# A change to a kernel

A Trainium2 kernel in raw Bass. Each change is traced through the code before it is run; then its result is given, and at the end why.

## The inputs

From the reference program:

~~~python
D_MODEL = 1024
BATCH = 1
SEQ = 2048
DEPTH = 2
DEC_BATCH = 1
DEC_SEQ = 64
PAST_LEN = 2048
CHUNK = 64
HEAD_DIM = 64
QBLK = 128
BRANCH_W = D_MODEL // 2
H_A = BRANCH_W // HEAD_DIM
A_BACK_CHUNKS = 8
A_WINDOW = A_BACK_CHUNKS * CHUNK
A_REL_CLIP = 128
H_B = BRANCH_W // HEAD_DIM
FORGET_BIAS_INIT = 4.0
H_C = BRANCH_W // HEAD_DIM
KV_C = max(1, H_C // 4)
C_WINDOW = 128
C_BACK_CHUNKS = C_WINDOW // CHUNK
H_D = BRANCH_W // HEAD_DIM
H_IDX = 4
D_IDX = 64
TOPK_MAX = 256
NUM_BUCKETS = 32
T5_MAX_DISTANCE = 128
NORM_EPS = 1e-6
NEG_INF = -1e30
N_AB = DEPTH - DEPTH // 2
N_CD = DEPTH // 2
D_A = H_A * HEAD_DIM
D_B = H_B * HEAD_DIM
D_C = H_C * HEAD_DIM
D_D = H_D * HEAD_DIM
D_MIX = D_A + D_B
AB_SIZES = (D_A, D_A, D_A, D_A, D_B, D_B, D_B, D_B, H_B)
CD_SIZES = (D_C, KV_C * HEAD_DIM, KV_C * HEAD_DIM, D_C, D_D, HEAD_DIM, HEAD_DIM, H_IDX * D_IDX, D_IDX, H_IDX, D_D)
P_AB = sum(AB_SIZES)
P_CD = sum(CD_SIZES)
kernel_name = 'hybrid_chunk_stream_encoder_step'
~~~

The reference program's inputs, by name, type and shape:

~~~text
x_prompt: float32 [1, 2048, 1024]
x_sample: float32 [1, 64, 1024]
cache_a_k: float32 [1, 1, 512, 8, 64]
cache_a_v: float32 [1, 1, 512, 8, 64]
cache_b_k: float32 [1, 1, 2048, 8, 64]
cache_b_v: float32 [1, 1, 2048, 8, 64]
cache_b_logf: float32 [1, 1, 2048, 8]
cache_c_k: float32 [1, 1, 128, 2, 64]
cache_c_v: float32 [1, 1, 128, 2, 64]
cache_d_k: float32 [1, 1, 2048, 64]
cache_d_v: float32 [1, 1, 2048, 64]
cache_d_idx: float32 [1, 1, 2048, 64]
norm_g: float32 [2, 1024]
w_in_ab: float32 [1, 1024, 4104]
b_forget: float32 [1, 8]
a_rel_table: float32 [1, 257, 8]
w_out_ab: float32 [1, 1024, 1024]
w_in_cd: float32 [1, 1024, 2756]
sinks_c: float32 [1, 8]
w_out_cd: float32 [1, 1024, 1024]
t5_table: float32 [32, 16]
final_g: float32 [1024]
~~~

## The kernel

This version passes the check below. Parts that the changes do not touch are left out, as marked.

~~~python
import numpy as np
import concourse.bass as bass
from concourse import mybir
from contextlib import ExitStack
F32 = mybir.dt.float32
BF16 = mybir.dt.bfloat16
F32R = mybir.dt.float32r
I32 = mybir.dt.int32
ALU = mybir.AluOpType
ACT = mybir.ActivationFunctionType
AX = mybir.AxisListType
P = 128
# ... lines 13 to 17 left out
ROWS = NB * P
HD = 64
# ... lines 20 to 61 left out
    def sem(name):
        sems.append(nc.alloc_semaphore(f"{prefix}_{name}"))
        return sems[-1]
    return sb, ps, sem
class BiasTiles:
# ... lines 67 to 130 left out
    def keep(self, dve, n):
# ... lines 132 to 137 left out
        elif k == 1:
# ... lines 139 to 142 left out
def first_norm(nc, d, h_hi, h_lo):
    with ExitStack() as st:
        sb, ps, sem = allocate(nc, st, "norm1")
# ... lines 146 to 155 left out
        ident = sb("ident", [P, P])
        pT = [ps(f"pT{k}") for k in range(4)]
        consts, squared, varied, rooted, scaled, fixed, turned, kept, rounded, split = (sem(n) for n in (
            "consts", "squared", "varied", "rooted", "scaled", "fixed", "turned", "kept", "rounded", "split"))
# ... lines 160 to 165 left out
        with nc.Block() as block:
            @block.sync
            def _(sp):
                tiles.load(sp)
                sp.dma_start(g[:], d.g1).then_inc(consts, 16)
                sp.dma_start(ident[:], d.ident).then_inc(consts, 16)
# ... lines 172 to 195 left out
            def _(pool):
                nc.gpsimd.memset(expo[:], -0.5).then_inc(fixed, 1)
                pool.wait_ge(fixed, 1)
                for b in range(NB):
# ... lines 200 to 202 left out
                    nc.gpsimd.tensor_tensor(x[b % NX][:], x[b % NX][:], rstd[:, b:b + 1].broadcast_to([P, D]), ALU.mult
                                            ).then_inc(scaled, 1)
            @block.tensor
            def _(pe):
                pe.wait_ge(consts, 32)
                for b in range(NB):
                    pe.wait_ge(scaled, b + 1)
                    for q in range(G):
# ... lines 211 to 213 left out
                        for k in range(CHUNK_TILES):
                            f = (q * CHUNK_TILES + k) * P
                            last = nc.tensor.transpose(pT[u % 4][:, k * P:(k + 1) * P], x[b % NX][:, f:f + P], ident[:])
# ... lines 217 to 220 left out
            def _(dve):
                def variance(b):
                    dve.wait_ge(squared, b + 1)
                    nc.vector.tensor_scalar(var[:, b:b + 1], ss[:, b:b + 1], 1.0 / D, EPS, ALU.mult, ALU.add
# ... lines 225 to 233 left out
                for b in range(NB):
# ... lines 235 to 238 left out
                    for q in range(G):
# ... lines 240 to 242 left out
                        nc.vector.tensor_tensor(h[b % 2][:, ks, :],
                                                pT[u % 4][:].rearrange("p (k n) -> p k n", k=CHUNK_TILES),
                                                g[:, ks].unsqueeze(2).broadcast_to([P, CHUNK_TILES, P]),
                                                ALU.mult).then_inc(kept, 1)
# ... lines 247 to 313 left out
def project_semaphores(sem, banks=2):
# ... lines 315 to 317 left out
def project_ab(nc, d, h_hi, h_lo):
    GW = BANK // 2
    PASSES, GROUPS = 2, 4 * HALF // GW
    with ExitStack() as st:
        sb, ps, sem = allocate(nc, st, "ab")
# ... lines 323 to 399 left out
        with nc.Block() as block:
# ... lines 401 to 479 left out
            def _(dve):
# ... lines 481 to 489 left out
                nc.vector.scalar_tensor_tensor(az[:], z[:], -1.0, z[:], ALU.mult, ALU.max).then_inc(chain, 1)
# ... lines 491 to 500 left out
HEADS = 8
# ... lines 502 to 504 left out
class KeyPlan:
    def __init__(self, caches):
# ... lines 507 to 511 left out
        for h, (kind, n_cache) in enumerate(zip(self.kinds, self.n_cache)):
            for first in range(0, NB, GROUP):
# ... lines 514 to 527 left out
                elif kind == "B":
                    pieces = [(t, max(0, t - first), GROUP - max(0, t - first)) for t in range(first + GROUP)]
                elif first == 0:
# ... lines 531 to 580 left out
        for t, i0, n, at in pieces:
# ... lines 582 to 592 left out
def attention_by_keys(nc, d, caches, q_src, k_src, v_src, ck_src, cv_src, out_dst):
    plan = KeyPlan(caches)
    NH, kinds, n_cache, WIDEST = 2 * HEADS, plan.kinds, plan.n_cache, max(caches.values())
# ... lines 596 to 598 left out
    AUX = HD + 4
    VW = HD + 1
    with ExitStack() as st:
        sb, ps, sem = allocate(nc, st, "attAB")
        pair = range(2)
        ident = sb("ident", [P, P])
# ... lines 605 to 612 left out
        q_b = [sb(f"q_b{j}", [AUX, ROWS], F32R) for j in pair]
        k_a = [sb(f"k_a{j}", [P, ROWS], F32R) for j in pair]
        k_b = [sb(f"k_b{j}", [AUX, ROWS], F32R) for j in pair]
        c_a = [sb(f"c_a{j}", [P, WIDEST * P], F32R) for j in pair]
        c_b = [sb(f"c_b{j}", [AUX, WIDEST * P], F32R) for j in pair]
        v = [sb(f"v{j}", [P, NB, VW]) for j in pair]
        v_c = [sb(f"v_c{j}", [P, WIDEST, VW]) for j in pair]
        only_q = sb("only_q", [AUX, 1])
        shown = sb("shown", [AUX, 1])
        ident_r = sb("ident_r", [P, P], F32R)
        NPT = 4
        pt = [sb(f"pt{k}", [P, BANK]) for k in range(NPT)]
        mx = [sb(f"mx{k}", [P, GROUP, 8]) for k in pair]
        nm = [sb(f"nm{k}", [P, GROUP, 1]) for k in pair]
        shift = [sb(f"shift{k}", [P, GROUP, FORGET], F32R) for k in pair]
        o_t = [sb(f"o_t{k}", [VW, BANK]) for k in pair]
        rs = [sb(f"rs{k}", [P, GROUP, 1]) for k in pair]
        o = [sb(f"o{k}", [P, NB, PAIR]) for k in pair]
        p_s = [ps(f"p_s{k}") for k in pair]
        p_t = [ps(f"p_t{k}") for k in range(3)]
        p_o = [ps(f"p_o{k}") for k in pair]
        p_x = ps("p_x")
        raw_in = [sem(f"raw_in{k}") for k in pair]
        forget_in = [sem(f"forget_in{k}") for k in pair]
        v_in = [sem(f"v_in{k}") for k in pair]
        (consts, fixed, ident_kept, rounded, copied, q_split, k_split, scored, s_free, negated, shifted, t_done, exped, valued, o_kept,
         turned, inverted, o_out, o_stored) = (sem(n) for n in (
            "consts", "fixed", "ident_kept", "rounded", "q_copied", "q_split", "k_split", "scored", "s_free", "negated", "shifted", "t_done",
            "exped", "valued", "o_kept", "turned", "inverted", "o_out", "o_stored"))
# ... lines 642 to 650 stand in the diff
            m = ITEMS * h + n
            if n == 2:
                sp.wait_ge(k_split, 2 * h + 1)
            elif n == 1 and h:
                sp.wait_ge(k_split, 2 * h)
            elif h:
                sp.wait_ge(q_split, h)
            src = (k_src, q_src, ck_src)[n](h)
            for half in (slice(0, HD), slice(HD, P)):
                if n == 2:
                    dst = raw[m % 2][half, 0:n_cache[h] * P]
                else:
                    dst = raw[m % 2][half, :].rearrange("p (r c) -> p r c", c=BANK)
                sp.dma_start(dst, src).then_inc(raw_in[m % 2], 16)
        def forget_loads(sp, h):
            j = h % 2
            sp.wait_ge(valued, plan.last_of_head[h - 2] + 1)
            g = h - HEADS
            for dst, src in ((k_b[j][FORGET:AUX, 0:SEQ], d.nf[0, :, g, 0:SEQ]),
                             (k_b[j][FORGET:AUX, SEQ:ROWS], d.nf[1, :, g, SEQ:ROWS]),
                             (c_b[j][FORGET:AUX, :], d.nf[1, :, g, 0:SEQ])):
# ... lines 672 to 676 left out
                sp.wait_ge(bias_turned, 2 * (h - 1))
            sp.dma_start(bias[j][:], d.bias_a[h]).then_inc(bias_in[j], 16)
        def value_loads(pool, h):
            j = h % 2
            if h >= 2:
                pool.wait_ge(valued, plan.last_of_head[h - 2] + 1)
            prompt, own = v_src(h)
            pool.dma_start(v[j][:, 0:LAST, 0:HD], prompt).then_inc(v_in[j], 16)
            pool.dma_start(v[j][:, LAST, 0:HD], own).then_inc(v_in[j], 16)
            pool.dma_start(v_c[j][:, 0:n_cache[h], 0:HD], cv_src(h)).then_inc(v_in[j], 16)
        def store(sp, p):
            sp.wait_ge(o_out, (2 * p + 2) * (NU // NH))
            sp.dma_start(out_dst(p), o[p % 2][:]).then_inc(o_stored, 16)
        def round_item(act, h, n):
            j, m = h % 2, ITEMS * h + n
            act.wait_ge(raw_in[m % 2], 32 * (m // 2 + 1))
            if h >= 2:
                act.wait_ge(valued, plan.last_of_head[h - 2] + 1)
            hi, w, scale = ((k_a, ROWS, 1.0), (q_a, ROWS, HD ** -0.5), (c_a, n_cache[h] * P, 1.0))[n]
# ... lines 696 to 701 stand in the diff
            dve.wait_ge(copied, h + 1)
            nc.vector.scalar_tensor_tensor(q_a[j][HD:P, :], raw[m % 2][HD:P, 0:ROWS], HD ** -0.5,
                                           q_a[j][HD:P, :].bitcast(F32), ALU.mult, ALU.subtract).then_inc(q_split, 1)
        def split_keys(pool, h, n):
            j, m = h % 2, ITEMS * h + n
            pool.wait_ge(rounded, m + 1)
            hi, lo, w = ((k_a, k_b, ROWS), None, (c_a, c_b, n_cache[h] * P))[n]
            nc.gpsimd.tensor_tensor(lo[j][0:HD, 0:w], raw[m % 2][0:HD, 0:w], hi[j][0:HD, 0:w].bitcast(F32), ALU.subtract
                                    ).then_inc(k_split, 1)
        def kind_of(c):
            return kinds[plan.units[plan.chunks[c][0]][0]]
        def bank_free(pe, g):
            if g >= 2:
                last = plan.order[g - 2]
                if isinstance(last, int):
                    pe.wait_ge(s_free, last + 1)
                elif last[0] == "row":
                    pe.wait_ge(row_kept, last[1] + 1)
                else:
                    pe.wait_ge(bias_kept, 2 * last[1] + last[2] + 1)
        with nc.Block() as block:
# ... lines 723 to 733 stand in the diff
                        if n == 1 and kinds[h] == "B":
                            forget_loads(sp, h)
                    if h % 2 == 1 and h >= 3:
                        store(sp, h // 2 - 1)
                store(sp, NH // 2 - 1)
                sp.wait_ge(o_stored, 16 * (NH // 2))
            @block.gpsimd
            def _(pool):
                for h in range(NH):
                    value_loads(pool, h)
                    split_keys(pool, h, 0)
                    split_keys(pool, h, 2)
                    if kinds[h] == "A":
                        j = h % 2
                        pool.wait_ge(bias_kept, 2 * h + 2)
                        at = BAND + 1
                        while at < len(BIAS_ORDER):
                            n = 1
                            while at + n < len(BIAS_ORDER) and BIAS_ORDER[at + n] == BIAS_ORDER[at] + n:
                                n += 1
                            first = BIAS_ORDER[at]
                            done = nc.gpsimd.tensor_copy(bias_t[j][:, at * P:(at + n) * P], bias_t[j][:, first * P:(first + n) * P])
                            at += n
                        done.then_inc(bias_laid, 1)
            @block.tensor
            def _(pe):
                def operands(h, b, t):
                    j = h % 2
                    if b < LAST or t == n_cache[h]:
                        k0 = t if b < LAST else LAST
                        return k_a[j], k_b[j], slice(k0 * P, (k0 + 1) * P)
                    return c_a[j], c_b[j], slice(t * P, (t + 1) * P)
                def maximum(m):
                    u, i, _, a, n = plan.maxima[m]
                    h, blocks = plan.units[u]
                    j, b, g = h % 2, blocks[i], plan.use[m]
# ... lines 770 to 775 stand in the diff
                            pe.wait_ge(forget_in[j], 16 * 3 * ((h - HEADS) // 2 + 1))
                    if b == LAST and a == 0:
                        pe.wait_ge(k_split, 2 * h + 2)
                    bank_free(pe, g)
                    tiles = b + 1 if b < LAST else n_cache[h] + 1
                    rows = slice(b * P, (b + 1) * P)
                    if b < LAST:
                        parts = [(0, k_a[j], k_b[j], a, n)]
                    else:
                        old = min(n, n_cache[h] - a)
                        parts = [(0, c_a[j], c_b[j], a, old)] if old > 0 else []
                        if a + n > n_cache[h]:
                            parts.append((n - 1, k_a[j], k_b[j], LAST, 1))
                    diagonal = kinds[h] == "B" and a + n == tiles
                    for x, (at, hi, lo, k0, w) in enumerate(parts):
                        out, ks = p_s[g % 2][:, at * P:(at + w) * P], slice(k0 * P, (k0 + w) * P)
                        nc.tensor.matmul(out, q_a[j][:, rows], hi[:, ks], start=(x == 0), stop=False)
                        done = nc.tensor.matmul(out, q_b[j][:, rows], lo[:, ks], start=False,
                                                stop=(x + 1 == len(parts) and not diagonal))
# ... lines 795 to 797 left out
                def shift_row(u):
# ... lines 799 to 801 left out
                    for i in range(len(blocks)):
                        done = nc.tensor.matmul(p_s[g % 2][0:FORGET, i * P:(i + 1) * P], shift[u % 2][:, i, :], ident_r[:],
                                                start=(i == 0), stop=(i + 1 == len(blocks)))
                    done.then_inc(row_turned, 1)
                def turn_bias(h):
                    j = h % 2
                    pe.wait_ge(bias_in[j], 16 * (h // 2 + 1))
                    for x, offsets in enumerate((range(0, 4), range(4, 5))):
                        g = plan.use["bias", h, x]
                        bank_free(pe, g)
                        for n, o in enumerate(offsets):
                            done = nc.tensor.transpose(p_s[g % 2][:, n * P:(n + 1) * P],
                                                       bias[j][:, (BAND - o) * P:(BAND - o + 1) * P], ident[:])
                        done.then_inc(bias_turned, 1)
                def scores(c):
# ... lines 817 to 823 left out
                    for x, (t, i0, n, at) in enumerate(pieces):
# ... lines 825 to 829 left out
                        done = nc.tensor.matmul(out, lo[:, ks], q_b[j][:, cols], start=False,
# ... lines 831 to 835 left out
                def values(c):
# ... lines 837 to 839 left out
                    if c == plan.chunks_of[u][0] and u >= 2:
                        pe.wait_ge(o_kept, u - 1)
                    if c == plan.first_of_head[h]:
                        pe.wait_ge(v_in[j], 16 * 3 * (h // 2 + 1))
                    pe.wait_ge(exped, c + 1)
                    for x, (t, i0, n, at) in enumerate(pieces):
                        if blocks[0] < LAST:
                            left = v[j][:, t, :]
                        else:
                            left = v_c[j][:, t, :] if t < n_cache[h] else v[j][:, LAST, :]
                        end = c == plan.chunks_of[u][-1] and x + 1 == len(pieces)
                        done = nc.tensor.matmul(p_o[u % 2][0:VW, i0 * P:(i0 + n) * P], left, pt[c % NPT][:, at * P:(at + n) * P],
                                                start=(c == plan.chunks_of[u][0] and x == 0), stop=end)
                    done.then_inc(valued, 1)
                def turn(u):
                    pe.wait_ge(o_kept, u + 1)
                    if u >= 1:
                        pe.wait_ge(o_out, u)
                    for i in range(len(plan.units[u][1])):
# ... lines 859 to 867 stand in the diff
                    if n:
                        shift_row(u - 1)
                shift_row(plan.early[-1])
                scores(0)
                scores(1)
                for c in range(NT):
                    if c + 2 < NT:
                        scores(c + 2)
                    for m in plan.max_at[c]:
                        maximum(m)
                    for u in plan.rows_at[c]:
                        shift_row(u)
                    for h in plan.bias_at[c]:
                        turn_bias(h)
                    values(c)
                    for u in plan.turn_at[c]:
                        turn(u)
                for u in plan.turn_at[NT] + plan.turn_at[NT + 1]:
                    turn(u)
            @block.scalar
            def _(act):
                def exponent(c):
                    w = plan.width[c]
                    act.wait_ge(t_done if kind_of(c) == "B" else t_biased, c + 1)
                    if c >= NPT:
                        act.wait_ge(valued, c - NPT + 1)
                    src = p_t[c % 3] if kind_of(c) == "B" else s_t[c % NST]
                    nc.scalar.activation(pt[c % NPT][:, 0:w], src[:, 0:w], ACT.Exp).then_inc(exped, 1)
                def keep_row(u):
                    h, blocks = plan.units[u]
                    g = plan.use["row", u]
                    w = len(blocks) * P
                    act.wait_ge(row_turned, u + 1)
                    nc.scalar.activation(q_b[h % 2][SHIFT:FORGET, blocks[0] * P:blocks[0] * P + w],
                                         p_s[g % 2][SHIFT:FORGET, 0:w], ACT.Copy).then_inc(row_kept, 1)
                def keep(u):
                    w = len(plan.units[u][1]) * P
                    act.wait_ge(valued, plan.chunks_of[u][-1] + 1)
# ... lines 906 to 911 stand in the diff
                    keep_row(u)
                for c in range(NT):
                    exponent(c)
                    for u in plan.rows_at[c]:
                        keep_row(u)
                    if c >= 1 and plan.chunks[c - 1][0] != plan.chunks[c][0]:
                        keep(plan.chunks[c - 1][0])
                    if c in places:
                        round_item(act, *places[c])
                keep(NU - 1)
            @block.vector
            def _(dve):
                def reduce(m):
                    u, i, nth, a, n = plan.maxima[m]
                    g = plan.use[m]
                    dve.wait_ge(scored, m + 1)
                    out, src = mx[u % 2][:, i, nth:nth + 1], p_s[g % 2][:, 0:n * P]
                    h, blocks = plan.units[u]
                    if kinds[h] == "B":
                        nc.vector.tensor_reduce(out, src, AX.X, ALU.max).then_inc(s_free, 1)
                    else:
                        b = blocks[i]
                        col = (a - b + BAND if b < LAST else a) * P
                        if m >= 2:
                            dve.wait_ge(s_free, m - 1)
                        if m == plan.max_of[plan.units_of[h][0]][0]:
                            dve.wait_ge(bias_in[h % 2], 16 * (h // 2 + 1))
                        nc.vector.tensor_tensor_reduce(
                            out=junk[m % 2][:, 0:n * P], in0=src, in1=bias[h % 2][:, col:col + n * P], scale=1.0, scalar=LOWEST,
                            op0=ALU.add, op1=ALU.max, accum_out=out).then_inc(s_free, 1)
                def negate(u):
                    n = len(plan.units[u][1])
                    nths = plan.maxima[plan.max_of[u][-1]][2] + 1
                    hi, lo = (shift[u % 2][:, 0:n, SHIFT + x:SHIFT + x + 1] for x in range(2))
                    dve.wait_ge(s_free, plan.max_of[u][-1] + 1)
                    nc.vector.tensor_reduce(nm[u % 2][:, 0:n, :], mx[u % 2][:, 0:n, 0:nths], AX.X, ALU.max, negate=True
                                            ).then_inc(negated, 1)
                    dve.wait_ge(negated, 2 * u + 1)
                    if u >= 2:
                        dve.wait_ge(row_turned, u - 1)
# ... lines 952 to 957 stand in the diff
                        g = plan.use["bias", h, x]
                        if h >= 2:
                            dve.wait_ge(bias_laid, h - 1)
                        dve.wait_ge(bias_turned, 2 * h + x + 1)
                        nc.vector.tensor_copy(bias_t[j][:, x * BANK:x * BANK + w], p_s[g % 2][:, 0:w]).then_inc(bias_kept, 1)
                def add_bias(c):
                    h = plan.units[plan.chunks[c][0]][0]
                    if c == plan.first_of_head[h]:
                        dve.wait_ge(bias_laid, h + 1)
                    if c >= NST:
                        dve.wait_ge(exped, c - NST + 1)
                    dve.wait_ge(t_done, c + 1)
                    for at, n, x in plan.bias_runs(c):
                        done = nc.vector.tensor_tensor(s_t[c % NST][:, at * P:(at + n) * P], p_t[c % 3][:, at * P:(at + n) * P],
                                                       bias_t[h % 2][:, x * P:(x + n) * P], ALU.add)
                    done.then_inc(t_biased, 1)
                def output(u):
                    h, blocks = plan.units[u]
                    n, p = len(blocks), h // 2
                    view = p_x[:].rearrange("p (i c) -> p i c", c=P)
                    dve.wait_ge(turned, u + 1)
                    nc.vector.reciprocal(rs[u % 2][:, 0:n, :], view[:, 0:n, HD:VW]).then_inc(inverted, 1)
                    dve.wait_ge(inverted, u + 1)
                    if u % (2 * NU // NH) == 0 and p >= 2:
                        dve.wait_ge(o_stored, 16 * (p - 1))
# ... lines 983 to 1008 stand in the diff
                    for m in plan.max_of[u]:
                        reduce(m)
                    negate(u)
                add_bias(0)
                add_bias(1)
# ... lines 1014 to 1019 stand in the diff
                            negate(plan.maxima[m][0])
                    for h in plan.bias_at[c]:
                        keep_bias(h)
                    for u in plan.turn_at[c]:
                        output(u)
                    if c in places and places[c][1] == 1:
                        split_queries(dve, places[c][0])
                for u in plan.turn_at[NT] + plan.turn_at[NT + 1]:
                    output(u)
BLOCK_ORDER = list(range(NB))
NQ, MOST = 3, 2
class BlockPlan:
    def __init__(self, kind, n_cache):
        self.n_cache = n_cache
        self.block = BLOCK_ORDER if kind == "D" else list(range(NB))
        self.units = [(p, x) for p in range(NB) for x in range(2)]
        self.parts, self.parts_of = [], []
        self.fills, self.fills_of = [], []
        self.chunks, self.chunks_of = [], []
# ... lines 1039 to 1118 left out
def attention_by_blocks(nc, d, kind, q_first, key_srcs, out_dst):
# ... lines 1120 to 1122 left out
    NK = {"C": 2, "D": 1}[kind]
    SHIFT = HD
    AUX = HD + 2
    VW = HD + 1
    NRAW, NPT, NST, NMASK, NES = 4, 4, 3, 3, 8
    with ExitStack() as st:
        sb, ps, sem = allocate(nc, st, "att" + kind)
        pair, kvs = range(2), range(NK)
        ident = sb("ident", [P, P])
        ident_r = sb("ident_r", [P, P], F32R)
        raw = [sb(f"raw{k}", [P, RC * BANK]) for k in pair]
        k_a = [sb(f"k_a{g}", [P, ROWS], F32R) for g in kvs]
        k_b = [sb(f"k_b{g}", [AUX, ROWS], F32R) for g in kvs]
        c_a = [sb(f"c_a{g}", [P, n_cache * P], F32R) for g in kvs]
        c_b = [sb(f"c_b{g}", [AUX, n_cache * P], F32R) for g in kvs]
        v = [sb(f"v{g}", [P, NB, VW]) for g in kvs]
        v_c = [sb(f"v_c{g}", [P, n_cache, VW]) for g in kvs]
        q_raw = [sb(f"q_raw{k}", [P, HEADS, P]) for k in range(NRAW)]
        q_a = [sb(f"q_a{k}", [P, HEADS, P], F32R) for k in range(NQ)]
        q_b = [sb(f"q_b{k}", [AUX, HEADS, P], F32R) for k in range(NQ)]
        only_q = sb("only_q", [AUX, 1])
# ... lines 1144 to 1150 left out
        shift = [sb(f"shift{k}", [P, GROUP, AUX], F32R) for k in pair]
        o_t = [sb(f"o_t{k}", [VW, BANK]) for k in pair]
# ... lines 1153 to 1169 left out
        (consts, fixed, ident_kept, bias_turned, bias_kept, key_rounded, key_split, v_in, q_rounded, q_copied, q_split,
         mask_turned, mask_kept, near_q, near_k, scored, part_done, negated, shifted, row_turned, row_kept, t_done, t_biased,
         exped, valued, o_kept, turned, inverted, o_out, sink_less, sink_out, sinks_set) = (sem(n) for n in (
            "consts", "fixed", "ident_kept", "bias_turned", "bias_kept", "key_rounded", "key_split", "v_in", "q_rounded",
# ... lines 1174 to 1181 left out
        FIXED = 4 * NK + 2 + 2
# ... lines 1183 to 1186 left out
        def key_loads(sp, m):
            g, n = items[m]
            if m >= 2:
                sp.wait_ge(key_split, m - 1)
            own, cached = key_srcs(g)[0:2]
            for half in (slice(0, HD), slice(HD, P)):
                if n == 1:
                    sp.dma_start(raw[m % 2][half, 0:n_cache * P], cached).then_inc(raw_in[m % 2], 16)
                else:
                    sp.dma_start(raw[m % 2][half, :].rearrange("p (r c) -> p r c", c=BANK), own).then_inc(raw_in[m % 2], 16)
        def query_loads(sp, b):
            c = plan.block[b]
            if b >= NRAW:
                sp.wait_ge(q_split, b - NRAW + 1)
            for half in (slice(0, HD), slice(HD, P)):
                for odd in range(2):
                    src = d.qg2[q_first:q_first + TUNITS].rearrange("(c r) p n -> r p c n", r=RC)[
                        c // CHUNK_TILES, odd * HD:(odd + 1) * HD, :, c % CHUNK_TILES * P:(c % CHUNK_TILES + 1) * P]
                    dst = q_raw[b % NRAW][half].rearrange("p (c o) n -> p c o n", o=2)[:, :, odd, :]
                    sp.dma_start(dst, src).then_inc(q_in[b % NRAW], 16)
# ... lines 1207 to 1214 left out
            sp.dma_start(msk[b % NMASK][:, 0:w], src).then_inc(mask_in[b % NMASK], 16)
        def store(sp, b):
            sp.wait_ge(o_out, 2 * b + 2)
            sp.dma_start(out_dst(plan.block[b]), o[b % 2][:]).then_inc(o_stored[b % 2], 16)
        def value_loads(pool, g):
            prompt, own, cached = key_srcs(g)[2:]
            pool.dma_start(v[g][:, 0:LAST, 0:HD], prompt).then_inc(v_in, 16)
            pool.dma_start(v[g][:, LAST, 0:HD], own).then_inc(v_in, 16)
            pool.dma_start(v_c[g][:, :, 0:HD], cached).then_inc(v_in, 16)
        def bank_free(pe, g):
            if g >= 3:
                last = plan.order[g - 3]
                if last[0] == "fill":
                    pe.wait_ge(part_done, plan.last_part[last[1]] + 1)
                elif last[0] == "row":
                    pe.wait_ge(row_kept, last[1] + 1)
                else:
                    pe.wait_ge(mask_kept, plan.masks_before[last[1]] + last[2] + 1)
        with nc.Block() as block:
# ... lines 1234 to 1250 stand in the diff
                    query_loads(sp, b)
                for b in range(2, NB):
                    if b + NRAW - 3 < NB:
                        query_loads(sp, b + NRAW - 3)
                    if kind == "D" and b + 1 < NB:
                        mask_loads(sp, b + 1)
                    if b >= 3:
                        store(sp, b - 3)
                for b in range(NB - 3, NB):
                    store(sp, b)
                sp.wait_ge(o_stored[0], 16 * (LAST // 2 + 1))
                sp.wait_ge(o_stored[1], 16 * (LAST // 2))
            @block.gpsimd
            def _(pool):
                def prepare(b):
                    s = b % NQ
                    pool.wait_ge(q_rounded, b + 1)
                    nc.gpsimd.tensor_scalar(q_b[s][:], q_a[s][0:AUX].bitcast(F32), only_q[:, 0:1], None, ALU.mult
                                            ).then_inc(q_copied, 1)
# ... lines 1270 to 1288 left out
                pool.wait_ge(fixed, FIXED)
# ... lines 1290 to 1318 left out
            def _(pe):
                def operands(x, p, t):
                    g, b = group(x), plan.block[p]
                    if b < LAST or t == n_cache:
                        k0 = t if b < LAST else LAST
                        return k_a[g], k_b[g], k0
                    return c_a[g], c_b[g], t
                def turn_bias():
                    for n in range(4):
                        bank = (p_t + p_o)[n]
                        for y in range(4):
                            h = n % 2 * 4 + y
                            col = (1 - n // 2) * P
                            done = nc.tensor.transpose(bank[:, y * P:(y + 1) * P], bias[:, h, col:col + P], ident[:])
                        done.then_inc(bias_turned, 1)
# ... lines 1334 to 1343 left out
                def fill(f):
# ... lines 1345 to 1361 left out
                    for y, (i, a, n, at) in enumerate(runs):
# ... lines 1363 to 1366 left out
                        done = nc.tensor.matmul(out, q_b[s][:, h, :], lo[:, ks], start=False, stop=(y + 1 == len(runs)))
                    done.then_inc(scored, 1)
                def shift_row(u):
# ... lines 1370 to 1372 left out
                    for i in range(GROUP):
                        done = nc.tensor.matmul(p_s[g % 3][0:AUX, i * P:(i + 1) * P], shift[u % 2][:, i, :], ident_r[:],
                                                start=(i == 0), stop=(i + 1 == GROUP))
                    done.then_inc(row_turned, 1)
                def scores(c):
# ... lines 1378 to 1384 left out
                    elif c >= 2:
# ... lines 1386 to 1390 left out
                    done = nc.tensor.matmul(out, lo[:, ks], q_b[s][:, hs, :], start=False, stop=plan.by_dve[c])
# ... lines 1392 to 1396 left out
                def values(c):
# ... lines 1398 to 1408 left out
                    else:
                        left = v_c[g][:, t, :] if t < n_cache else v[g][:, LAST, :]
                    nc.tensor.matmul(p_o[u % 2][0:VW, :], left, pt[c % NPT][:], start=(c == first), stop=(c == last)
                                     ).then_inc(valued, 1)
                def turn(u):
# ... lines 1414 to 1416 left out
                    for i in range(GROUP):
                        done = nc.tensor.transpose(p_x[:, i * P:i * P + VW], o_t[u % 2][:, i * P:(i + 1) * P], ident[0:VW, 0:VW])
                    done.then_inc(turned, 1)
                pe.wait_ge(consts, N_CONST)
                pe.wait_ge(fixed, FIXED)
                pe.wait_ge(ident_kept, 1)
                turn_bias()
# ... lines 1424 to 1450 left out
            def _(act):
# ... lines 1452 to 1469 left out
                def keep_row(u):
                    b, x = plan.units[u]
                    g = plan.use["row", u]
                    act.wait_ge(row_turned, u + 1)
                    nc.scalar.activation(q_b[b % NQ][SHIFT:AUX, x * GROUP:(x + 1) * GROUP, :],
                                         p_s[g % 3][SHIFT:AUX, :].rearrange("p (h n) -> p h n", n=P), ACT.Copy).then_inc(row_kept, 1)
                def exp_sinks(u):
                    act.wait_ge(sink_less, u + 1)
                    if u >= NES:
                        act.wait_ge(o_out, u - NES + 1)
                    nc.scalar.activation(e_sink[u % NES][:], sunk[u % 2][:], ACT.Exp).then_inc(sink_out, 1)
                def exponent(c):
                    if plan.by_dve[c]:
                        act.wait_ge(t_biased, plan.biased[c])
                    else:
                        act.wait_ge(t_done, c + 1)
                    if c >= NPT:
                        act.wait_ge(valued, c - NPT + 1)
                    src = s_t[plan.biased[c] % NST] if plan.by_dve[c] else p_t[c % 2]
                    nc.scalar.activation(pt[c % NPT][:], src[:], ACT.Exp).then_inc(exped, 1)
                def keep(u):
                    act.wait_ge(valued, plan.chunks_of[u][-1] + 1)
# ... lines 1492 to 1497 stand in the diff
                    round_queries(b)
                for m in range(1, len(items)):
                    round_keys(m)
                for b in plan.early_blocks:
                    for k in range(plan.masks_before[b + 1] - plan.masks_before[b]):
                        keep_mask(b, k)
                for u in plan.early:
                    keep_row(u)
                    if kind == "C":
                        exp_sinks(u)
                for c in range(NT):
                    exponent(c)
                    for u in plan.rows_at[c]:
                        keep_row(u)
                        if kind == "C":
                            exp_sinks(u)
                    for b in plan.blocks_at[c]:
                        round_queries(b)
                    for b, k in plan.masks_at[c]:
# ... lines 1517 to 1521 left out
            def _(dve):
                def split_keys(m):
                    g, n = items[m]
                    hi, lo, w = ((k_a, k_b, ROWS), (c_a, c_b, n_cache * P))[n]
# ... lines 1526 to 1528 left out
                def split_queries(b):
                    s = b % NQ
                    dve.wait_ge(q_copied, b + 1)
                    nc.vector.scalar_tensor_tensor(q_a[s][HD:P], q_raw[b % NRAW][HD:P], HD ** -0.5, q_a[s][HD:P].bitcast(F32),
                                                   ALU.mult, ALU.subtract).then_inc(q_split, 1)
# ... lines 1534 to 1539 left out
                def reduce(f):
# ... lines 1541 to 1544 left out
                    for m in parts:
# ... lines 1546 to 1551 left out
                        elif is_near:
# ... lines 1553 to 1576 left out
                def add_bias(c):
# ... lines 1578 to 1586 left out
                    elif n < 2:
# ... lines 1588 to 1594 left out
                def output(u):
# ... lines 1596 to 1598 left out
                    sums = view[:, :, HD:VW]
# ... lines 1600 to 1608 left out
                    nc.vector.tensor_tensor(o[b % 2][:, x * GROUP * HD:(x + 1) * GROUP * HD].rearrange("p (h c) -> p h c", c=HD),
                                            view[:, :, 0:HD], rs[u % 2][:].broadcast_to([P, GROUP, HD]), ALU.mult).then_inc(o_out, 1)
                for g in kvs:
                    for tile, first in ((k_b, HD), (c_b, HD)):
                        nc.vector.memset(tile[g][first:AUX, :].bitcast(F32), 1.0).then_inc(fixed, 1)
                    nc.vector.memset(v[g][:, :, HD:VW], 1.0).then_inc(fixed, 1)
                    nc.vector.memset(v_c[g][:, :, HD:VW], 1.0).then_inc(fixed, 1)
# ... lines 1616 to 1618 left out
                nc.vector.memset(only_q[HD:AUX, :], 0.0).then_inc(fixed, 1)
                dve.wait_ge(fixed, FIXED)
                dve.wait_ge(consts, N_CONST)
                nc.vector.tensor_copy(ident_r[:], ident[:]).then_inc(ident_kept, 1)
# ... lines 1623 to 1653 left out
def mix_out(nc, d, tag, o_dram, gate_of, w_dram, x_dram, g_dram, hT, rows_dram):
    final = hT is None
    with ExitStack() as st:
        sb, ps, sem = allocate(nc, st, tag)
        W_hi, W_lo = sb("W_hi", [P, KT, D], F32R), sb("W_lo", [P, KT, D], F32R)
        ident = sb("ident", [P, P])
        g = sb("g", [P, D] if final else [P, KT])
        expo = sb("expo", [P, 1])
        pair = range(2)
# ... lines 1663 to 1679 left out
        consts, fixed, passed_sp = sem("consts"), sem("fixed"), sem("passed_sp")
# ... lines 1681 to 1711 left out
        with nc.Block() as block:
            @block.sync
            def _(sp):
                sp.dma_start(ident[:], d.ident).then_inc(consts, 16)
# ... lines 1716 to 1776 left out
            def _(pool):
                nc.gpsimd.memset(expo[:], -0.5).then_inc(fixed, 1)
                pool.wait_ge(fixed, 1)
                def gate(n, s):
                    pool.wait_ge(sig[s], n + 1)
                    pool.wait_ge(rows_in[s], n * 48 + 48)
                    nc.gpsimd.tensor_tensor(gt[s][:], gt[s][:], sg[s][:], ALU.mult).then_inc(gated[s], 1)
                    pool.wait_ge(gated[s], n + 1)
                    nc.gpsimd.tensor_tensor(o[s][:], o[s][:], gt[s][:], ALU.mult).then_inc(mixed[s], 1)
# ... lines 1786 to 1796 left out
            def _(pe):
                pe.wait_ge(consts, 32)
                def lead(n, s):
# ... lines 1800 to 1802 left out
                    for q in range(G):
                        for k in range(CHUNK_TILES):
                            f = (q * CHUNK_TILES + k) * P
                            last = nc.tensor.transpose(pM[q][:, k * P:(k + 1) * P], o[s][:, f:f + P], ident[:])
# ... lines 1807 to 1819 left out
                def turn_normed(n, s):
# ... lines 1821 to 1823 left out
                    for q in range(G):
                        for k in range(CHUNK_TILES):
                            f = (q * CHUNK_TILES + k) * P
                            last = nc.tensor.transpose(pH[q][:, k * P:(k + 1) * P], xn[s][:, f:f + P], ident[:])
# ... lines 1828 to 1836 left out
            def _(dve):
# ... lines 1838 to 1848 left out
                def keep_normed(n, s):
                    for q in range(G):
                        dve.wait_ge(h_turned[s], n * G + q + 1)
                        ks = slice(q * CHUNK_TILES, (q + 1) * CHUNK_TILES)
                        nc.vector.tensor_tensor(hT[:, ks, bass.ds((n * 2 + s) * P, P)],
                                                pH[q][:].rearrange("p (k n) -> p k n", k=CHUNK_TILES),
                                                g[:, ks].unsqueeze(2).broadcast_to([P, CHUNK_TILES, P]),
                                                ALU.mult).then_inc(h_kept[s], 1)
                def trail(n, s):
# ... lines 1858 to 1864 left out
                    nc.vector.tensor_scalar(var[s][:], ss[s][:], 1.0 / D, EPS, ALU.mult, ALU.add).then_inc(varied[s], 1)
                    if final:
                        dve.wait_ge(normed[s], n + 1)
                        nc.vector.tensor_tensor(xn[s][:], xn[s][:], g[:], ALU.mult).then_inc(h_kept[s], 1)
                    elif not is_first(n, s):
# ... lines 1870 to 1875 left out
        sb, ps, sem = allocate(nc, st, "ix")
# ... lines 1877 to 1893 left out
def index_scores(nc, d, sc):
    with ExitStack() as st:
        sb, ps, sem = allocate(nc, st, "is")
# ... lines 1897 to 1922 left out
        with nc.Block() as block:
# ... lines 1924 to 1991 left out
            def _(dve):
# ... lines 1993 to 2007 left out
                for u, (n, h, a, w, end) in enumerate(units):
# ... lines 2009 to 2017 left out
                    if h == 0:
                        nc.vector.tensor_scalar(dst, rl[u % 3][:, 0:w * P], weight, None, ALU.mult).then_inc(summed, 1)
                    else:
                        dve.wait_ge(summed, place[(n, h - 1, a)] + 1)
                        nc.vector.scalar_tensor_tensor(dst, rl[u % 3][:, 0:w * P], weight, dst, ALU.mult, ALU.add
# ... lines 2023 to 2027 left out
def top_k(nc, d, sc, sem, sb):
# ... lines 2029 to 2046 left out
    fixed, equal, ranked, roomed, gated, greater, chosen, outed, sent = (sem(n) for n in (
        "fixed", "equal", "ranked", "roomed", "gated", "greater", "chosen", "outed", "sent"))
# ... lines 2049 to 2106 left out
    def masks(dve):
# ... lines 2108 to 2120 left out
        for k in range(N_SIGN):
# ... lines 2122 to 2124 left out
            nc.vector.tensor_scalar(junk[0][:, 0:w], sc[n][:], T[:, n:n + 1], -LOWEST, ALU.is_le, ALU.mult
# ... lines 2126 to 2130 left out
        at = 2 + 2 * N_SIGN
# ... lines 2132 to 2141 left out
        nc.vector.tensor_scalar(left[:], kept[:], -1.0, TOPK + 0.5, ALU.mult, ALU.add).then_inc(fixed, 1)
# ... lines 2143 to 2149 left out
        for n, w in enumerate(widths):
# ... lines 2151 to 2163 left out
            nc.vector.tensor_tensor(gate[:, 0:w], junk[n % 2][:, 0:w], gate[:, 0:w], ALU.mult).then_inc(chosen, 1)
# ... lines 2165 to 2184 left out
        sb, ps, sem = allocate(nc, st, "cd")
# ... lines 2186 to 2316 left out
def kernel(**inputs):
# ... lines 2318 to 2365 left out
    give("ident", _np.eye(P, dtype=_np.float32))
# ... lines 2367 to 2419 left out
~~~

## The check

Each version is built for the chip and then run in the instruction-level simulator with its race detector on. The run must end, and the outputs must be finite and agree with the reference within bounds. A version can fail by a data race, a semaphore race, a deadlock, NaN or inf, wrong values, a read of memory that it has not written, or a refusal by the build. The simulator fills memory that was never written with NaN and refuses most reads of bytes that still belong to an earlier tile.

## Change 1, to the kernel above

~~~diff
--- before.py
+++ after.py
@@ -642,9 +642,10 @@
         row_turned, row_kept, bias_turned, bias_kept, bias_laid, t_biased = (sem(n) for n in (
             "row_turned", "row_kept", "bias_turned", "bias_kept", "bias_laid", "t_biased"))
         bias_in = [sem(f"bias_in{k}") for k in pair]
-        ident_in = sem("ident_in")
+        ident_in, second_fixed = sem("ident_in"), sem("second_fixed")
         ITEMS = 3
-        FIXED = 2 * 5 + 2 + 2 + 4
+        FIXED = 5 + 2 + 2 + 2
+        SECOND = 5 + 2
         span = lambda h: plan.last_of_head[h] + 1 - plan.first_of_head[h]
         places = {plan.first_of_head[h] + span(h) * (1 + 2 * n) // 9: (h + 1, n) for h in range(NH - 1) for n in range(ITEMS)}
         def item_loads(sp, h, n):
@@ -696,6 +697,10 @@
             nc.scalar.activation(hi[j][:, 0:w], raw[m % 2][:, 0:w], ACT.Copy, scale=scale).then_inc(rounded, 1)
         def split_queries(dve, h):
             j, m = h % 2, ITEMS * h + 1
+            if h == 0:
+                dve.wait_ge(fixed, FIXED)
+            if h == 1:
+                dve.wait_ge(second_fixed, SECOND)
             dve.wait_ge(rounded, m + 1)
             nc.vector.tensor_scalar(q_b[j][0:FORGET, :], q_a[j][0:FORGET, :].bitcast(F32), only_q[0:FORGET, 0:1], None,
                                     ALU.mult).then_inc(copied, 1)
@@ -723,11 +728,13 @@
             @block.sync
             def _(sp):
                 sp.dma_start(ident[:], d.ident).then_inc(ident_in, 16)
+                item_loads(sp, 0, 0)
                 for h in range(NH):
                     if kinds[h] == "A":
                         bias_loads(sp, h)
                     for n in range(ITEMS):
-                        item_loads(sp, h, n)
+                        if h or n == 2:
+                            item_loads(sp, h, n)
                         if h == 0 and n == 1:
                             for dst, src in ((identb, d.identb), (tri, d.tri), (tri_t, d.tri_t)):
                                 sp.dma_start(dst[:], src).then_inc(consts, 16)
@@ -770,6 +777,8 @@
                     if m == 0 or plan.units[plan.maxima[m - 1][0]][0] != h:
                         pe.wait_ge(k_split, 2 * h + 1)
                         pe.wait_ge(q_split, h + 1)
+                        if h == 1:
+                            pe.wait_ge(second_fixed, SECOND)
                         if h == HEADS:
                             pe.wait_ge(consts, 48)
                         if kinds[h] == "B":
@@ -859,9 +868,9 @@
                         done = nc.tensor.transpose(p_x[:, i * P:i * P + VW], o_t[u % 2][:, i * P:(i + 1) * P], ident[0:VW, 0:VW])
                     done.then_inc(turned, 1)
                 pe.wait_ge(ident_in, 16)
+                turn_bias(0)
                 pe.wait_ge(fixed, FIXED)
                 pe.wait_ge(ident_kept, 2)
-                turn_bias(0)
                 for n, u in enumerate(plan.early):
                     for m in plan.max_of[u]:
                         maximum(m)
@@ -906,6 +915,7 @@
                     if u >= 2:
                         act.wait_ge(turned, u - 1)
                     nc.scalar.activation(o_t[u % 2][:, 0:w], p_o[u % 2][0:VW, 0:w], ACT.Copy).then_inc(o_kept, 1)
+                item_loads(act, 0, 1)
                 for n in range(ITEMS):
                     round_item(act, 0, n)
                 for u in plan.early:
@@ -952,6 +962,17 @@
                     nc.vector.tensor_copy(hi, nm[u % 2][:, 0:n, :]).then_inc(negated, 1)
                     dve.wait_ge(negated, 2 * u + 2)
                     nc.vector.tensor_tensor(lo, nm[u % 2][:, 0:n, :], hi.bitcast(F32), ALU.subtract).then_inc(shifted, 1)
+                def fix_second(x):
+                    if x < 3:
+                        nc.vector.memset((k_b, c_b, q_b)[x][1][HD:AUX, :].bitcast(F32), 1.0).then_inc(second_fixed, 1)
+                    elif x == 3:
+                        nc.vector.memset(v[1][:, :, HD:VW], 1.0).then_inc(second_fixed, 1)
+                        nc.vector.memset(v_c[1][:, :, HD:VW], 1.0).then_inc(second_fixed, 1)
+                    else:
+                        tile = (k_b, c_b)[x - 4]
+                        dve.wait_ge(second_fixed, x - 3)
+                        nc.vector.tensor_scalar(tile[1][HD:AUX, :], tile[1][HD:AUX, :].bitcast(F32), shown[HD:AUX, 0:1], None,
+                                                ALU.mult).then_inc(second_fixed, 1)
                 def keep_bias(h):
                     j = h % 2
                     for x, w in enumerate((BANK, P)):
@@ -983,26 +1004,23 @@
                     nc.vector.tensor_tensor(o[p % 2][:, blocks[0]:blocks[0] + n, h % 2 * HD:(h % 2 + 1) * HD],
                                             view[:, 0:n, 0:HD], rs[u % 2][:, 0:n, :].broadcast_to([P, n, HD]), ALU.mult
                                             ).then_inc(o_out, 1)
-                for j in pair:
-                    nc.vector.memset(k_b[j][HD:AUX, :].bitcast(F32), 1.0).then_inc(fixed, 1)
-                    nc.vector.memset(c_b[j][HD:AUX, :].bitcast(F32), 1.0).then_inc(fixed, 1)
-                    nc.vector.memset(q_b[j][HD:AUX, :].bitcast(F32), 1.0).then_inc(fixed, 1)
-                    nc.vector.memset(v[j][:, :, HD:VW], 1.0).then_inc(fixed, 1)
-                    nc.vector.memset(v_c[j][:, :, HD:VW], 1.0).then_inc(fixed, 1)
+                nc.vector.memset(k_b[0][HD:AUX, :].bitcast(F32), 1.0).then_inc(fixed, 1)
+                nc.vector.memset(q_b[0][HD:AUX, :].bitcast(F32), 1.0).then_inc(fixed, 1)
                 for k in pair:
                     nc.vector.memset(shift[k][:].bitcast(F32), 0.0).then_inc(fixed, 1)
                 nc.vector.memset(only_q[0:HD, :], 1.0).then_inc(fixed, 1)
                 nc.vector.memset(only_q[HD:AUX, :], 0.0).then_inc(fixed, 1)
                 dve.wait_ge(ident_in, 16)
+                nc.vector.tensor_copy(ident_r[:], ident[:]).then_inc(ident_kept, 1)
                 nc.vector.tensor_reduce(shown[HD:AUX, :], ident[HD:AUX, HD:FORGET], AX.X, ALU.max).then_inc(ident_kept, 1)
-                dve.wait_ge(ident_kept, 1)
-                dve.wait_ge(fixed, FIXED - 4)
-                for tile, w in ((k_b, ROWS), (c_b, WIDEST * P)):
-                    for j in pair:
-                        nc.vector.tensor_scalar(tile[j][HD:AUX, :], tile[j][HD:AUX, :].bitcast(F32), shown[HD:AUX, 0:1], None,
-                                                ALU.mult).then_inc(fixed, 1)
-                dve.wait_ge(fixed, FIXED)
-                nc.vector.tensor_copy(ident_r[:], ident[:]).then_inc(ident_kept, 1)
+                nc.vector.memset(c_b[0][HD:AUX, :].bitcast(F32), 1.0).then_inc(fixed, 1)
+                nc.vector.memset(v[0][:, :, HD:VW], 1.0).then_inc(fixed, 1)
+                nc.vector.memset(v_c[0][:, :, HD:VW], 1.0).then_inc(fixed, 1)
+                dve.wait_ge(ident_kept, 2)
+                dve.wait_ge(fixed, FIXED - 2)
+                for tile in (k_b, c_b):
+                    nc.vector.tensor_scalar(tile[0][HD:AUX, :], tile[0][HD:AUX, :].bitcast(F32), shown[HD:AUX, 0:1], None,
+                                            ALU.mult).then_inc(fixed, 1)
                 keep_bias(0)
                 split_queries(dve, 0)
                 for u in plan.early:
@@ -1014,6 +1032,8 @@
                 for c in range(NT):
                     if c + 2 < NT and kind_of(c + 2) == "A":
                         add_bias(c + 2)
+                    if c < 6:
+                        fix_second(c)
                     for m in plan.max_at[c]:
                         reduce(m)
                         if m == plan.max_of[plan.maxima[m][0]][-1]:
@@ -1234,17 +1254,15 @@
             @block.sync
             def _(sp):
                 sp.dma_start(ident[:], d.ident).then_inc(consts, 16)
+                key_loads(sp, 0)
                 sp.dma_start(bias[:], (d.bias_c if kind == "C" else d.bias_d).rearrange("h p n -> p h n")).then_inc(consts, 16)
                 if kind == "C":
                     sp.dma_start(sink[:], d.sinks.broadcast_to([P, HEADS])).then_inc(consts, 16)
                 else:
                     sp.dma_start(identb[:], d.identb).then_inc(consts, 16)
-                key_loads(sp, 0)
-                query_loads(sp, 0)
                 if kind == "D":
                     for b in range(NMASK):
                         mask_loads(sp, b)
-                query_loads(sp, 1)
                 for m in range(1, len(items)):
                     key_loads(sp, m)
                 for b in range(2, NRAW - 1):
@@ -1492,6 +1510,8 @@
                     if u >= 2:
                         act.wait_ge(turned, u - 1)
                     nc.scalar.activation(o_t[u % 2][:], p_o[u % 2][0:VW, :], ACT.Copy).then_inc(o_kept, 1)
+                query_loads(act, 0)
+                query_loads(act, 1)
                 act.wait_ge(fixed, FIXED)
                 round_keys(0)
                 for b in plan.early_blocks:
~~~

### Trace

1. Hunks in order.
- 642: adds `second_fixed`; `FIXED` becomes 5+2+2+2 = 11, `SECOND` is 7.
- 696: `split_queries` waits `fixed` at h 0 and `second_fixed` at h 1.
- 723: sync issues item (0,0) first and skips (0,0) and (0,1) in the loop. `raw`, `raw_in`.
- 770: `maximum` waits `second_fixed` at h 1.
- 859: `turn_bias(0)` moves ahead of two waits. `p_s`, `bias`, `ident`.
- 906: scalar queue issues item (0,1).
- 952, 1014: `fix_second(x)` writes constant rows of `k_b[1]`, `c_b[1]`, `q_b[1]`, `v[1]`, `v_c[1]` for c 0 to 5.
- 983: set-up keeps only slot 0; `ident_r` is copied earlier.
- 1234, 1492: `key_loads(sp, 0)` moves up; query loads 0 and 1 go to the scalar queue. `q_raw`, `q_in`.

2. Count of `fixed`. `k_b[0]` and `q_b[0]` give 2, two `shift` memsets 4, two `only_q` memsets 6, then `c_b[0]`, `v[0]`, `v_c[0]` 9. `dve.wait_ge(fixed, FIXED - 2)` is 9, exactly all memsets. The two `tensor_scalar` give 11. `pe.wait_ge(fixed, FIXED)` is met only when all are complete. The old constant 18 matches the old list (10+2+2+4), so there is no hidden increment.

3. Count of `second_fixed`. x 0, 1, 2 give 3; x 3 gives two, so 5; x 4 and 5 give 7, which is `SECOND`. At x=4 the wait is for 1, the `k_b[1]` memset; at x=5 it is for 2, the `c_b[1]` memset. All increments come from VectorE, which the Trainium skill (VectorE queue as strict FIFO, TensorE page) describes as in order. Each tensor_scalar therefore reads completed ones. It also reads `shown`, already covered by `dve.wait_ge(ident_kept, 2)`.

4. Can VectorE block itself at `split_queries(dve, 1)`? It waits for 7, and the seventh increment is issued in trip c=5. The place is `span(0) * 3 // 9`. GROUP is four blocks, as `BANK` width and `[P, GROUP, ...]` imply, and NB is 17 from 2048/128 plus the `LAST` tile. Bias offsets are 0 to 4, as `range(0, 4), range(4, 5)` show. For head 0 of kind A the first unit has 1+2+3+4 = 10 block pairs, at least 3 chunks of four. The three middle units have 20 pairs each, at least 5 chunks each. The last unit needs at least 1. The span is therefore at least 19, and 20 if four cache tiles plus its own are used. 19*3//9 = 6. Trip 6 follows trip 5, so `fix_second(5)` has been issued. The chunk lines are left out, but `pt` of width BANK bounds a chunk at four pairs, and a looser packing only makes the place later. No self-wait.

5. Does TensorE need slot 1 sooner? `maximum` for head 1 already waits `q_split` for 2, which comes from VectorE at trip 6 or later. Its new wait for 7 precedes its first read of `k_b[1]` and `q_b[1]`. Scores and values of head 1 stand after that maximum on TensorE, assuming its shift row precedes its scores; `row_turned` depends on that row anyway. The `VW` column of `v[1]` is covered by the same wait. A cycle would need VectorE trips 0 to 5 to depend on head 1 work; the head 1 maxima already depended on trip 6, so none is added.

6. Writers around slot 1. `split_keys` on gpsimd writes `lo[j][0:HD, ...]`, partitions 0 to 63; the new writes start at `HD`. `value_loads` writes columns 0:HD, the memset HD:VW. These are disjoint bytes. `split_queries` writes `q_b[1][0:FORGET, :]`, overlapping the memset from HD, and would be a write-after-write: the new wait for `SECOND` before it closes that. `keep_row` on ScalarE writes `SHIFT:FORGET` after `row_turned`, behind TensorE's wait. `forget_loads` for head 9 waits for `valued` of head 7, hence also behind it.

7. Slot 0 and `shift`. The old wait for FIXED before the `ident_r` copy is gone. `keep_bias(0)` reads PSUM and writes `bias_t` only. Then `split_queries(dve, 0)` waits for 11 before reading `only_q` and overwriting `q_b[0]`. `negate`, which writes `shift`, stands after it. The memsets are complete by then.

8. Identity. `ident_kept` is now the copy then the reduction; both sit behind `dve.wait_ge(ident_in, 16)`. VectorE waits 2 before using `shown`; TensorE waits 2 before `ident_r` is read in `shift_row`. Does the early `turn_bias(0)` need either? Its transposes read `bias[0]` and `ident`, guarded by `bias_in` and `pe.wait_ge(ident_in, 16)`. They write the bias banks under `bank_free`, and the plan's order is unchanged. VectorE's `keep_bias(0)` waits for `bias_turned`, which no longer needs anything of VectorE.

9. `raw_in`. Item m=0 from sync gives `raw_in[0]` 32; m=1 from the scalar queue gives `raw_in[1]` 32. `round_item` waits 32*(0+1) in both. Item m=2 waits `k_split` ≥ 1, after `rounded` 1, so its increments 33 to 64 follow the first wait. Item m=3 is on sync, waits `q_split` ≥ 1, which follows ScalarE's wait on item 1, and raises `raw_in[1]` to 64. Two queues share the semaphore, but their increments are separated. The skill's warning about two in-flight DMAs sharing a semaphore does not bite: the two halves of one item are awaited as the full 32. Middle items are unchanged. With h=0, n=1 the loop still issues `identb`, `tri`, `tri_t`.

10. Scalar-queue loads. The Trainium skill (DMA page) allows a plain DMA from ACT through HWDGE. Source and destination are the former ones, with no cast. `item_loads(act, 0, 1)` has neither wait branch, since h is 0 and n is 1. The source was written in an earlier block; the old sync load likewise had no semaphore inside this block. The barrier at the block's end is not printed, so nothing more can be read from it. ScalarE issues before its first wait, so it cannot starve itself.

11. Blocks attention. `query_loads(act, 0)` and `(act, 1)` fill `q_raw[0]` and `q_raw[1]`, 64 each. Sync starts at b=2 from `range(2, NRAW - 1)`, then 3, 4 up to 16: none missing, none double. b=4 reuses `q_in[0]` only after `q_split` ≥ 1, reached after block 0 was rounded; b=5 likewise waits for 2. Moving `key_loads(sp, 0)` changes neither `consts` totals nor `raw_in` order; m=0 has no wait. Masks keep their own semaphores.

12. Legality. The `fix_second` operands are the former shapes with index 1, start partition 64, SBUF. No tile grows. The riskiest new access is the late memset of `q_b[1]` against `split_queries(dve, 1)`, closed by `dve.wait_ge(second_fixed, SECOND)` and by place 6 or later. No fault was found; what remains is the unprinted barrier and the left-out plan lines. The forecast is a pass.

Verdict before the run: it passes the check (chance of passing: 88 in 100).

### Result

The version passed the check. It also gave the right result on a Trainium2 chip.

## Why change 1 passed

A near version failed with a data race:

~~~text
RaceCondition: Serialization hazard (Pool instruction with Q7 core 4 writing SBUF partitions 64-79 then Pool instruction with Q7 core 0 writing SBUF partitions 64-79): the earlier instruction is Pool instruction #59 and engine Pool is only synchronized with Pool instructions through #52 when the current instruction issues; two Q7 cores both reading, or both writing, the same 16 SBUF partitions at the same time can corrupt data and hang the Pool engine (seen on trn2 hardware). Make the Pool engine wait for the earlier instruction's completion before it issues the current one.
Earlier instruction:
[cut]
~~~

From that version to this one:

~~~diff
--- before.py
+++ after.py
@@ -747,17 +747,5 @@
             @block.gpsimd
             def _(pool):
-                def second_slot():
-                    for tile in (k_b, c_b, q_b):
-                        nc.gpsimd.memset(tile[1][HD:AUX, :].bitcast(F32), 1.0).then_inc(second_fixed, 1)
-                    nc.gpsimd.memset(v[1][:, :, HD:VW], 1.0).then_inc(second_fixed, 1)
-                    nc.gpsimd.memset(v_c[1][:, :, HD:VW], 1.0).then_inc(second_fixed, 1)
-                    pool.wait_ge(second_fixed, 5)
-                    pool.wait_ge(ident_kept, 2)
-                    for tile in (k_b, c_b):
-                        nc.gpsimd.tensor_scalar(tile[1][HD:AUX, :], tile[1][HD:AUX, :].bitcast(F32), shown[HD:AUX, 0:1], None,
-                                                ALU.mult).then_inc(second_fixed, 1)
                 for h in range(NH):
-                    if h == 1:
-                        second_slot()
                     value_loads(pool, h)
                     split_keys(pool, h, 0)
@@ -975,4 +963,15 @@
                     dve.wait_ge(negated, 2 * u + 2)
                     nc.vector.tensor_tensor(lo, nm[u % 2][:, 0:n, :], hi.bitcast(F32), ALU.subtract).then_inc(shifted, 1)
+                def fix_second(x):
+                    if x < 3:
+                        nc.vector.memset((k_b, c_b, q_b)[x][1][HD:AUX, :].bitcast(F32), 1.0).then_inc(second_fixed, 1)
+                    elif x == 3:
+                        nc.vector.memset(v[1][:, :, HD:VW], 1.0).then_inc(second_fixed, 1)
+                        nc.vector.memset(v_c[1][:, :, HD:VW], 1.0).then_inc(second_fixed, 1)
+                    else:
+                        tile = (k_b, c_b)[x - 4]
+                        dve.wait_ge(second_fixed, x - 3)
+                        nc.vector.tensor_scalar(tile[1][HD:AUX, :], tile[1][HD:AUX, :].bitcast(F32), shown[HD:AUX, 0:1], None,
+                                                ALU.mult).then_inc(second_fixed, 1)
                 def keep_bias(h):
                     j = h % 2
@@ -1034,4 +1033,6 @@
                     if c + 2 < NT and kind_of(c + 2) == "A":
                         add_bias(c + 2)
+                    if c < 6:
+                        fix_second(c)
                     for m in plan.max_at[c]:
                         reduce(m)
~~~

The easiest place to break is which engine writes the constant rows of slot 1. `fix_second` writes `[HD:AUX, :]`, starting at partition 64, from the Vector queue. The printed Pool compute instructions of this block, `split_keys` and the `bias_t` copy, then start at partition 0, so each Q7 core keeps the same partitions.

The near version issued those memsets on Pool. Its message names core 4, then core 0, both writing partitions 64-79. Core 4 there means an operand that starts at 0; core 0 means one that starts at 64. The likely pair is head 0's last `bias_t` `tensor_copy`, which raises only `bias_laid`, and the first `second_slot` memset of `k_b[1]`: Pool has no wait between them. The rule comes from the message; a skill page adds that consecutive Pool instructions are no barrier between cores. Different bytes do not help.

On VectorE the late writes need two more things. `if c < 6: fix_second(c)` is issued before `split_queries(dve, 1)`, which the trace places at trip 6 or later from partly left-out lines. `pe.wait_ge(second_fixed, SECOND)` and the same count on VectorE hold the readers until all 3 + 2 + 2 = 7 increments have come.

The trace in hindsight. The forecast was right. Steps 3 to 6 decided it: seven increments, all from VectorE, the seventh issued at trip 5 and VectorE's wait for all seven at trip 6 or later. One statement in step 12 is false: not all `fix_second` operands start at partition 64, since `v[1][:, :, HD:VW]` and `v_c[1][:, :, HD:VW]` start at partition 0. That is harmless here, because they are the former shapes and stay on VectorE. Step 4 rested on left-out chunk lines and an inferred packing, step 5 on an assumed order of the head 1 shift row; the pass settles both doubts in the simulator. Step 10 left the barrier between blocks open, and the run showed no race there. The correct result on the chip is reported for this version. Step 6 compared Pool's `split_keys` with the new writes by bytes only. That was enough here because the new writes are not on Pool, but the core mapping that felled the near version was not weighed.

To carry over. When set-up memsets on a slice such as `[HD:AUX]` move between engines, check on Pool whether neighbouring instructions start at another partition with no Pool wait between them. When they move later on a queue, check that the last increment is issued before that queue's own wait for it.
